# A change to a kernel

A Trainium2 kernel in Tile. Each change is traced through the code before it is run; then its result is given, and at the end why.

## The inputs

From the reference program:

~~~python
D_MODEL = 1024
BATCH = 1
SEQ = 128
DEPTH = 2
DEC_BATCH = 1
DEC_SEQ = 512
PAST_LEN = 128
GRID_W = 64
N_BRANCH = 4
BRANCH_W = D_MODEL // 2
SSM_GROUP = 16
SSM_GROUPS = BRANCH_W // SSM_GROUP
SSM_STATE = 64
FFT_GROUPS = 4
FFT_GW = BRANCH_W // FFT_GROUPS
MLA_HEADS = 8
NOPE_DIM = 64
ROPE_DIM = 32
V_DIM = BRANCH_W // MLA_HEADS
QK_DIM = NOPE_DIM + ROPE_DIM
Q_RANK = 3 * D_MODEL // 8
KV_RANK = D_MODEL // 4
ROPE_THETA = 10000.0
CONV_W = 3
D_FF = -(-8 * D_MODEL // (3 * 256)) * 256
Q_BLOCK = 128
EPS = 1e-6
OFF_SSM = 0
OFF_FFT = OFF_SSM + BRANCH_W
OFF_CQ = OFF_FFT + BRANCH_W
OFF_CKV = OFF_CQ + Q_RANK
OFF_KPE = OFF_CKV + KV_RANK
OFF_CONV = OFF_KPE + ROPE_DIM
IN_COLS = OFF_CONV + 3 * BRANCH_W
kernel_name = 'hybrid_diffusion_trunk_step'
~~~

The reference program's inputs, by name, type and shape:

~~~text
x_prompt: float32 [1, 128, 1024]
x_sample: float32 [1, 512, 1024]
cache_ckv: float32 [1, 2, 128, 256]
cache_kpe: float32 [1, 2, 128, 32]
state_ssm: float32 [1, 2, 2, 32, 64, 2]
c: float32 [1, 1024]
c_ctx: float32 [1024]
norm_mix_g: float32 [2, 1024]
norm_ffn_g: float32 [2, 1024]
w_ada: float32 [2, 1024, 6144]
b_ada: float32 [2, 6144]
w_in: float32 [2, 1024, 3232]
q_a_norm_g: float32 [2, 384]
kv_a_norm_g: float32 [2, 256]
w_uq: float32 [2, 384, 768]
w_ukv: float32 [2, 256, 1024]
q_norm_g: float32 [2, 96]
k_norm_g: float32 [2, 96]
ssm_lam_re: float32 [2, 2, 32, 64]
ssm_lam_im: float32 [2, 2, 32, 64]
ssm_log_dt: float32 [2, 2, 32]
ssm_b_re: float32 [2, 2, 32, 64, 16]
ssm_b_im: float32 [2, 2, 32, 64, 16]
ssm_c_re: float32 [2, 2, 32, 16, 64]
ssm_c_im: float32 [2, 2, 32, 16, 64]
ssm_d: float32 [2, 512]
w_glu: float32 [2, 512, 512]
conv_w: float32 [2, 3, 512]
w_branch: float32 [2, 4, 512, 1024]
w_gate: float32 [2, 1024, 4096]
b_gate: float32 [2, 4096]
w_out: float32 [2, 1024, 1024]
w_ffn_in: float32 [2, 1024, 5632]
w_ffn_out: float32 [2, 2816, 1024]
~~~

## The kernel

This version passes the check below. Parts that the changes do not touch are left out, as marked.

~~~python
import math
from contextlib import ExitStack, nullcontext
import numpy as np
import concourse.bass as bass
import concourse.tile as tile
from concourse import mybir
F32 = mybir.dt.float32
F32R = mybir.dt.float32r
AF = mybir.ActivationFunctionType
ALU = mybir.AluOpType
AX = mybir.AxisListType
PSUM = bass.MemoryType.PSUM
DRAM = bass.MemoryType.DRAM
L = 2
D = 1024
KD = 8
LAT = 512
CTX = 128
NT = LAT + CTX
HALF = NT // 2
NF = 22
NH = 8
EPS = 1e-6
TWO_PI = 2.0 * math.pi
ROUND = 12582912.0
WRAW = 3
AHEAD = 400
PACE0 = 2.0
LOOK = 4
MLOAD = 1.5
MDELAY = 4.0
MCOPY = 3.0
MURG = True
MGRP0 = 2
MGRP = 4
SLOAD = 12.0
RPACE0 = 6.0
RSTART = 8.0
NSKEW = 2
NWAIT = 1.5
FURG = True
FDELAY = 1.5
SPACE = 3.0
SLAST = 6.0
WSP = 3
MPRI = 50
WADA = 2
MFIRST = 6.0
PV_DELAY = 1.8
P_DELAY = 4500.0
FFN_ROUNDS = [(0, 8), (8, 16), (16, 22)]
V_GMIX, V_GFFN, V_BADA, V_BGATE, V_QA, V_KVA, V_GQ, V_GK, V_CONV, V_DSK, NV = (
    0, 8, 16, 64, 96, 99, 101, 102, 103, 115, 123)
def _tokens():
    lat = np.array([k * 8 + s for s in range(8) for k in range(64)])
    ctx = np.array([k * 8 + s for s in range(8) for k in range(16)])
    return lat, ctx
def _rope_cols():
    r = np.concatenate([np.arange(0, 32, 2), np.arange(1, 32, 2)])
    rs = np.concatenate([np.arange(1, 32, 2), np.arange(0, 32, 2)])
    return r, rs
def _constants():
    lat, ctx = _tokens()
    c = {}
    c["ident"] = np.eye(128)
    pos = np.arange(LAT)
    inv = 10000.0 ** (-np.arange(8) / 8.0)
# ... lines 68 to 101 left out
def _tiles(w):
    kt, n = w.shape[0] // 128, w.shape[1] // 128
    return w.reshape(kt, 128, n, 128).transpose(2, 1, 0, 3)
def _cols(v):
    return v.reshape(-1, 128).T
def pack(I):
# ... lines 108 to 131 left out
    o["wgate"] = np.stack([_tiles(I["w_gate"][l]) for l in range(L)])
    o["wout"] = np.stack([_tiles(I["w_out"][l]) for l in range(L)])
    o["wfi"] = np.stack([_tiles(I["w_ffn_in"][l]) for l in range(L)])
    o["wfo"] = np.stack([_tiles(I["w_ffn_out"][l]) for l in range(L)])
    vec = np.zeros((L, 128, NV), np.float32)
    for l in range(L):
# ... lines 138 to 166 left out
OUTS = {"yT": (128, KD, NT), "ockv": (L, 128, 2, CTX), "okpe": (L, CTX, 32), "ossm": (L, 128, 32, 2)}
def unpack(R):
    lat, ctx = _tokens()
    r, _ = _rope_cols()
# ... lines 171 to 181 left out
class Program:
    def __init__(self, tc, A, O, taps=None):
        self.tc, self.nc, self.A, self.O, self.taps = tc, tc.nc, A, O, taps or {}
        self.n = 0
        self.now = 0.0
        self.ntags = (("hh", 9), ("hl", 9))
        self.sides = []
        self.mods = {}
        self.tables = None
        self.inside = False
        self.slots = [[False, 0.0] for _ in range(2)]
    def nm(self, s):
        self.n += 1
        return f"{s}_{self.n}"
    def tap(self, name, ap):
        if name in self.taps:
            self.nc.gpsimd.dma_start(out=self.taps[name], in_=ap)
    def t(self, pool, shape, tag, dt=F32, bufs=None):
        kw = {} if bufs is None else {"bufs": bufs}
        return pool.tile(shape, dt, name=self.nm(tag), tag=tag, **kw)
    def mm(self, out, lhsT, rhs, par=1, **kw):
        n = 1
        for d in rhs.shape[1:]:
            n *= d
        self.now += (max(n / 2.4 if n >= 256 else 213.0, 0) if rhs.dtype == F32R else n / 0.6) / par + 3.0
        self.nc.tensor.matmul(out, lhsT, rhs, **kw)
    def tr(self, out, in_, ident):
        self.now += 110.0
        self.nc.tensor.transpose(out, in_, ident)
    def side(self, gen, urgent=False):
        s = {"gen": gen, "at": self.now, "done": False, "urgent": urgent}
        self.sides.append(s)
        return s
    def advance(self, s):
        assert not self.inside
        self.inside = True
        with self.tc.high_priority() if s["urgent"] else nullcontext():
            try:
                s["at"] = self.now + 1000.0 * next(s["gen"])
            except StopIteration:
                s["done"] = True
                self.sides.remove(s)
        self.inside = False
    def tick(self):
        while not self.inside:
            s = next((s for s in self.sides if s["at"] <= self.now), None)
            if s is None:
                return
            self.advance(s)
    def idle(self):
        s = min(self.sides, key=lambda s: s["at"])
        self.now = max(self.now, s["at"])
        self.advance(s)
    def need(self, *sides):
        for s in sides:
            while not s["done"]:
                self.tick()
                if not s["done"]:
                    self.idle()
    def wait(self, us):
        end = self.now + 1000.0 * us
        while True:
            self.tick()
            if not self.sides or min(s["at"] for s in self.sides) >= end:
                break
            self.idle()
        self.now = max(self.now, end)
    def acquire(self):
        while True:
            free = [(at, i) for i, (held, at) in enumerate(self.slots) if not held]
            if free and min(free)[0] <= self.now:
                break
            yield (min(free)[0] - self.now) / 1000.0 if free else 0.3
        i = min(free)[1]
        self.slots[i][0] = True
        ps = self.t(self.ps, [128, 2, 512], f"side{i}", bufs=1)
        return ps, i
    def release(self, i, us):
        self.slots[i] = [False, self.now + 1000.0 * us]
    def run(self, gen):
        out = []
        def g():
            out.append((yield from gen))
        self.need(self.side(g()))
        return out[0]
    def split(self, hi, lo, src):
        self.nc.scalar.copy(out=hi, in_=src)
        self.nc.vector.tensor_sub(out=lo, in0=src, in1=hi.bitcast(F32))
    def weights(self, dram, n):
        nc = self.nc
        with self.tc.high_priority(offset=AHEAD):
            raw = self.t(self.wp, [128, 1024], "wraw", bufs=WRAW)
            nc.sync.dma_start(out=raw[:, :n], in_=dram)
            hi = self.t(self.wp, [128, 1024], "whi", F32R, bufs=WSP)
            lo = self.t(self.wp, [128, 1024], "wlo", F32R, bufs=WSP)
            self.split(hi[:, :n], lo[:, :n], raw[:, :n])
        return hi, lo
    def main_ps(self):
        return self.t(self.ps, [128, 2, 512], "main", bufs=2)
    def gemm(self, ps, w, w0, wstep, m, xs, kts):
        for i, k in enumerate(kts):
            self.gemm_step(ps, w, w0 + i * wstep, m, xs[k], i == 0, i == len(kts) - 1)
            self.tick()
    def gemm_step(self, ps, w, a, m, x, first, last, halves=(0, 1)):
        hi, lo = w
        xh, xl = x
        for t, (ww, xx) in enumerate(((hi, xh), (lo, xh), (hi, xl))):
            for h in halves:
                self.mm(ps[:m, h, :HALF], ww[:, a:a + m], xx[:, h * HALF:(h + 1) * HALF],
                        start=(first and t == 0), stop=(last and t == 2))
    def chunk(self, dram, kt, xs):
        w = self.weights(dram.rearrange("p k m -> p (k m)"), kt * 128)
        ps = self.main_ps()
        self.gemm(ps, w, 0, 128, 128, xs, range(kt))
        return ps
    def chunk_by_halves(self, dram, kt, xs, use):
        w = self.weights(dram.rearrange("p k m -> p (k m)"), kt * 128)
        ps = self.main_ps()
        for h in range(2):
            for k in range(kt):
                self.gemm_step(ps, w, 128 * k, 128, xs[k], k == 0, k == kt - 1, (h,))
                self.tick()
            use(ps, (h,))
    def square_sums(self, ps, sqs, a, b, n, halves=(0, 1)):
        for h in halves:
            for k in range(a, b):
                j = 32 * (k % 4)
                self.mm(ps[j:j + 32, h, :HALF], self.ones[:, :32], sqs[k][:, h * HALF:(h + 1) * HALF],
                        par=b - a, start=(k < 4), stop=(k + 4 >= n), tile_position=(0, j))
    def mean_rstd(self, pool, sqs, n, count, tag, bufs=None):
        nc = self.nc
        ps, slot = yield from self.acquire()
        yield 0.9
        self.square_sums(ps, sqs, 0, n, n)
        rows = 32 * n
        yield from self.rstd(pool, ps, rows, count, (0, 1), tag, bufs)
        return ps.rearrange("p a b -> p (a b)")[:, :NT], slot
    def rstd(self, pool, ps, rows, count, halves, tag, bufs):
        nc = self.nc
        h0, n = halves[0], HALF * len(halves)
        s1 = self.t(pool, [128, NT], tag, bufs=bufs)
        nc.scalar.copy(out=s1[:rows, :n].rearrange("p (a b) -> p a b", b=HALF), in_=ps[:rows, h0:h0 + len(halves), :HALF])
        yield 1.0
        offs = [0, 128, 256, 384, 512] if n == NT else [0, 128, 192]
        m = len(offs)
        c = ps[:, halves[-1], 384:384 + 2 * m]
        for i, o in enumerate(offs):
            self.mm(c[:, 2 * i:2 * i + 2], s1[:rows, o:o + 128], self.c32[:rows, 0:2], start=True, stop=True)
        r = self.t(self.cp, [128, 2, 5], "rstd", bufs=2)
        nc.scalar.activation(out=r[:, 0, :m], in_=c.rearrange("p (a b) -> p a b", b=2)[:, :, 0],
                             func=AF.Sqrt, scale=1.0 / count, bias=self.eps)
        nc.vector.reciprocal(out=r[:, 1, :m], in_=r[:, 0, :m])
        d = self.t(pool, [128, 5, 128], tag, bufs=bufs)
        nc.vector.tensor_mul(out=d[:, :m], in0=self.ident.unsqueeze(1).to_broadcast([128, m, 128]),
                             in1=r[:, 1, :m].unsqueeze(2).to_broadcast([128, m, 128]))
        yield 1.8
        flat = ps.rearrange("p a b -> p (a b)")[:, 512 * h0:]
        for i, o in enumerate(offs):
            self.mm(flat[:, o:o + 128], self.ones, d[:, i, :], start=True, stop=True)
    def norm(self, pool, tags, groups=((0,), (1,))):
        nc = self.nc
        sqs, got, out = [], [0, 0], {}
        def feed(x, halves=(0, 1)):
            if not sqs:
                nc.scalar.activation(out=self.junk, in_=x[:, 0:1], func=AF.Sqrt, scale=0.0, bias=self.eps)
            if halves[0] == 0:
                tag, bufs = tags[len(sqs) % 2]
                sqs.append(self.t(pool, [128, NT], tag, bufs=bufs))
            o = slice(halves[0] * HALF, (halves[-1] + 1) * HALF)
            nc.scalar.activation(out=sqs[-1][:, o], in_=x[:, o], func=AF.Square)
            for h in halves:
                got[h] += 1
        def chain(halves):
            if halves[0] == 0:
                out["ps"], out["slot"] = yield from self.acquire()
                for a, b in ((0, 4), (4, 7)):
                    while min(got) < b:
                        yield 0.3
                    yield 0.9
                    self.square_sums(out["ps"], sqs, a, b, KD)
                out["begun"] = True
            while "begun" not in out or min(got[h] for h in halves) < KD:
                yield 0.3
            yield 0.9
            self.square_sums(out["ps"], sqs, KD - 1, KD, KD, halves)
            yield from self.rstd(pool, out["ps"], 128, D, halves, *tags[1])
        return feed, ([(halves, self.side(chain(halves), True)) for halves in groups], out)
    def normed(self, pool, norm, x, A, B, drams, tags, ready=None):
        nc = self.nc
        groups, out = norm
        ws = [self.weights(d.rearrange("p k m -> p (k m)"), 1024) for d in drams]
        xs = [tuple(self.t(self.xp, [128, NT], n, F32R) for n in ("xh", "xl")) for _ in range(KD)]
        pss = []
        for halves, side in groups:
            self.need(side)
            o = halves[0] * HALF
            r = out["ps"].rearrange("p a b -> p (a b)")[:, 512 * halves[0]:]
            parts = [(a, b, s) for a, b, s in ((0, HALF, 0), (HALF, LAT, 0), (LAT, NT, 1)) if a // HALF in halves]
            if len(halves) == 2:
                parts = [(0, LAT, 0), (LAT, NT, 1)]
            if not pss:
                self.wait(NWAIT)
            for k in range(KD + NSKEW):
                if k < KD:
                    if ready is not None:
                        ready(k)
                    tag, bufs = tags[k % 2]
                    t = self.t(pool, [128, NT], tag, bufs=bufs)
                    xh, xl = xs[k]
                    for a, b, s in parts:
                        nc.vector.scalar_tensor_tensor(out=t[:, a:b], in0=x[k][:, a:b], scalar=A[:, k, s:s + 1],
                                                       in1=r[:, a - o:b - o], op0=ALU.mult, op1=ALU.mult)
                    for a, b, s in parts:
                        nc.scalar.activation(out=xh[:, a:b], in_=t[:, a:b], func=AF.Identity, bias=B[:, k, s:s + 1])
                    for a, b, s in parts:
                        nc.vector.scalar_tensor_tensor(out=xl[:, a:b], in0=t[:, a:b], scalar=B[:, k, s:s + 1],
                                                       in1=xh.bitcast(F32)[:, a:b], op0=ALU.add, op1=ALU.subtract)
                    if k == KD - 1 and halves == groups[-1][0]:
                        self.release(out["slot"], 0.5)
                    self.wait(1.5 if k == 0 and not pss else 0.0)
                if not pss:
                    pss = [self.main_ps() for _ in ws]
                for c, kc in ((0, k), (1, k - NSKEW)):
                    if 0 <= kc < KD:
                        self.gemm_step(pss[c], ws[c], 128 * kc, 128, xs[kc], kc == 0, kc == KD - 1, halves)
                        self.tick()
        return xs, pss
    def setup(self, ctx):
        nc, tc, A = self.nc, self.tc, self.A
        pool = lambda name, **k: ctx.enter_context(tc.tile_pool(name=name, **k))
        self.cp = pool("const", bufs=1)
        self.xp = pool("xn", bufs=KD)
        self.wp = pool("w", bufs=3)
        self.ps = pool("ps", bufs=2, space=PSUM)
        self.dp = pool("dram", bufs=1, space=DRAM)
        cp = self.cp
        def const(name, shape):
            t = cp.tile(shape, F32, name=name)
            nc.scalar.dma_start(out=t, in_=A[name])
            return t
        cond = self.t(cp, [128, 2, 32], "rot", bufs=1)[:, 0, 0:16].rearrange("p (k s) -> p k s", s=2)
        nc.scalar.dma_start(out=cond, in_=A["cond"])
        self.vec = []
        for l in range(L):
            v = cp.tile([128, NV], F32, name=f"vec{l}")
            nc.scalar.dma_start(out=v, in_=A["vec"][l])
            self.vec.append(v)
# ... lines 429 to 431 left out
        for name, shape in late.items():
            setattr(self, name, cp.tile(shape, F32, name=name))
        self.late = list(late)
        self.junk = cp.tile([128, 1], F32, name="junk")
        self.ones = cp.tile([128, 128], F32, name="ones")
        nc.vector.memset(self.ones, 1.0)
        self.c32 = cp.tile([128, 2], F32, name="c32")
        nc.vector.memset(self.c32, 1.0 / 32.0)
        self.eps = cp.tile([128, 1], F32, name="eps")
        nc.vector.memset(self.eps, EPS)
        self.halfpi = cp.tile([128, 1], F32, name="halfpi")
        nc.vector.memset(self.halfpi, math.pi / 2)
        self.scond = cp.tile([128, KD, 38], F32, name="scond")
        nc.gpsimd.memset(self.scond, 0.0)
        nc.scalar.activation(out=self.scond[:, :, 6:8], in_=cond, func=AF.Silu)
        self.rot = [None] * L
        self.ada = [cp.tile([128, 48, 2], F32, name=f"ada{l}") for l in range(L)]
        self.mod = [cp.tile([128, 2, KD, 2], F32, name=f"mod{l}") for l in range(L)]
        d = lambda name, shape: self.dp.tile(shape, F32, name=name)
# ... lines 451 to 459 left out
    def modulation(self, l, a, t0, n, pool, early):
        nc = self.nc
        def load(t, c):
            w = self.t(pool, [128, 1024], "ada", bufs=5) if early else \
                self.t(pool, [128, 1024], "wada", bufs=WADA)
            with self.tc.high_priority(offset=0 if early else MPRI):
                nc.sync.dma_start(out=w, in_=self.A["wada"][l, a, t, c])
            return w
        w = load(t0, 0)
        if not early:
            yield MFIRST
        pm, slot = yield from self.acquire()
        for t in range(n):
            for c in range(2):
                if early and t + c > 0:
                    w = load(t0 + t, c)
                yield MLOAD if early else MDELAY
                for j in range(4):
                    self.mm(pm[32 * j:32 * j + 32, 0, :256], self.scond[:, 4 * c + j, 6 - 2 * t:38 - 2 * t],
                            w[:, 256 * j:256 * j + 256], par=4, start=(t == 0 and c == 0),
                            stop=(t == n - 1 and c == 1), tile_position=(0, 32 * j))
                if not early and t + c < n:
                    w = load(t0 + t + c, 1 - c)
        s = self.t(self.cp, [128, 256], "adas", bufs=1)
# ... lines 484 to 494 left out
    def modulations(self, l, sections, pool, early=False):
        n = MGRP0 if early else MGRP
        def run():
            for a in sections:
                for t in range(0, KD, n):
                    yield from self.modulation(l, a, t, n, pool, early)
                    for k in range(n):
                        self.mods[l, a, t + k] = True
        self.modside = self.side(run(), MURG)
    def modulated(self, l, a, t=KD - 1):
        while (l, a, t) not in self.mods:
            self.tick()
            if (l, a, t) not in self.mods:
                self.idle()
    def scale_cols(self, l, which, k0=0, k1=KD):
        v0 = (V_GMIX, V_GFFN)[which]
        self.nc.vector.scalar_tensor_tensor(
            out=self.mod[l][:, which, k0:k1], in0=self.ada[l][:, 8 + 24 * which + k0:8 + 24 * which + k1, :], scalar=1.0,
            in1=self.vec[l][:, v0 + k0:v0 + k1].unsqueeze(2).to_broadcast([128, k1 - k0, 2]), op0=ALU.add, op1=ALU.mult)
        return self.mod[l][:, which]
    def latents(self, pool, l, xs, first):
        nc, A, v = self.nc, self.A, self.vec[l]
        def low_rank(n, c0):
            raw, sq = [], []
            for i in range(n):
                ps = first[i] if c0 == 0 else self.chunk(A["win"][l, c0 + i], KD, xs)
                f = self.t(pool, [128, NT], "at")
                nc.scalar.copy(out=f.rearrange("p (a b) -> p a b", a=2), in_=ps[:, :, :HALF])
                q = self.t(pool, [128, NT], "at")
                nc.scalar.activation(out=q.rearrange("p (a b) -> p a b", a=2), in_=ps[:, :, :HALF], func=AF.Square)
                raw.append(f)
                sq.append(q)
            return raw, sq
# ... lines 528 to 543 left out
        def rotary_key(kpe):
# ... lines 545 to 555 left out
            sq = tmp[:, 384:576].rearrange("p (a b) -> p a b", a=6)
            nc.scalar.activation(out=sq, in_=kp[:, :, 0:32], func=AF.Square)
            self.sspe = self.t(pool, [128, 6], "sspe", bufs=1)
            nc.vector.tensor_reduce(out=self.sspe, in_=sq, op=ALU.add, axis=AX.X)
# ... lines 560 to 566 left out
        def q_norm(raw, sq):
            yield 1.5
            r, slot = yield from self.mean_rstd(pool, sq, 3, 384, "at")
            self.cq = []
            for i in range(3):
                f = self.t(pool, [128, NT], "at")
                nc.vector.scalar_tensor_tensor(out=f, in0=raw[i], scalar=v[:, V_QA + i:V_QA + i + 1], in1=r,
                                               op0=ALU.mult, op1=ALU.mult)
                hi, lo = self.t(pool, [128, NT], "at", F32R), self.t(pool, [128, NT], "at", F32R)
                self.split(hi, lo, f)
                self.cq.append((hi, lo))
            self.release(slot, 5.0)
        chains = [self.side(kv_norm(*low_rank(2, 0)))]
        w = self.t(self.wp, [128, 1024], "wraw", bufs=WRAW)
        nc.sync.dma_start(out=w[:, :256], in_=A["wkpe"][l].rearrange("p k m -> p (k m)"))
        ps = self.main_ps()
        for i in range(2):
            for t in range(2):
                for h in range(2):
                    for j in range(4):
                        k = 4 * i + j
                        self.mm(ps[32 * j:32 * j + 32, h, :HALF], w[:, 32 * k:32 * k + 32],
                                xs[k][t].bitcast(F32)[:, h * HALF:(h + 1) * HALF], par=4, start=(i == 0 and t == 0),
                                stop=(i == 1 and t == 1), tile_position=(0, 32 * j))
            self.tick()
        kpe = self.t(pool, [128, NT], "at")
        nc.scalar.copy(out=kpe.rearrange("p (a b) -> p a b", a=2), in_=ps[:, :, :HALF])
# ... lines 594 to 597 left out
    def keys_values(self, pk, pool, l):
        nc, A = self.nc, self.A
        wk = self.weights(A["wuk"][l].rearrange("p k m -> p (k m)"), 1024)
        wv = self.weights(A["wuv"][l].rearrange("p k m -> p (k m)"), 1024)
        self.kn = self.t(pk, [128, 6, 512], "kn", bufs=1)
        self.v = self.t(pk, [128, 6, 512], "v", bufs=1)
        ss = self.t(pool, [128, 6, 8], "ssk", bufs=1)
        for i in range(6):
            ps = self.main_ps()
            for b, (hi, lo) in enumerate((wk, wv)):
                for k in range(2):
                    ch, cl = (c[:, 128 * i:128 * i + 128] for c in self.ckv[k])
                    for t, (c, w) in enumerate(((ch, hi), (ch, lo), (cl, hi))):
                        self.mm(ps[:, b, :], c, w[:, 512 * k:512 * k + 512],
                                start=(k == 0 and t == 0), stop=(k == 1 and t == 2))
                    self.tick()
            sq = self.t(pool, [128, NH, 64], "at")
            nc.scalar.activation(out=sq.rearrange("p a b -> p (a b)"), in_=ps[:, 0, :], func=AF.Square)
            nc.vector.tensor_reduce(out=ss[:, i, :], in_=sq, op=ALU.add, axis=AX.X)
            nc.vector.tensor_copy(out=self.kn[:, i, :], in_=ps[:, 0, :])
            nc.scalar.copy(out=self.v[:, i, :], in_=ps[:, 1, :])
        nc.vector.tensor_add(out=ss, in0=ss, in1=self.sspe.unsqueeze(2).to_broadcast([128, 6, 8]))
        nc.scalar.activation(out=ss, in_=ss, func=AF.Sqrt, scale=1.0 / 96.0, bias=self.eps)
        self.rk = self.t(pk, [128, 6, 8], "rk", bufs=1)
        nc.vector.reciprocal(out=self.rk, in_=ss)
    def queries(self, pk, pool, l):
        nc, A, v = self.nc, self.A, self.vec[l]
# ... lines 625 to 627 left out
        def sums(h, sq):
            j = h % 4
            for b in range(2):
                self.mm(st[32 * j:32 * j + 32, b, :HALF], self.selq[:, h // 4, :],
                        sq[:, b * HALF:(b + 1) * HALF], start=(h < 4), stop=(h >= 4),
                        tile_position=(0, 32 * j))
        for c in range(4):
            w = self.weights(A["wuq"][l, c].rearrange("p a k m -> p (a k m)"), 768)
            for e in range(2):
                h = 2 * c + e
                ps = self.main_ps()
                self.gemm(ps, w, 384 * e, 128, 128, self.cq, range(3))
                sq = self.t(pool, [128, NT], "at")
                nc.scalar.activation(out=sq.rearrange("p (a b) -> p a b", a=2), in_=ps[:, :, :HALF], func=AF.Square)
                nc.vector.scalar_tensor_tensor(out=self.q[:, h, :].rearrange("p (a b) -> p a b", a=2),
                                               in0=ps[:, :, :HALF], scalar=v[:, V_GQ:V_GQ + 1],
# ... lines 644 to 648 left out
        def norms():
# ... lines 650 to 660 left out
            for i in range(5):
                nc.scalar.activation(out=t[:, i], in_=flat[:, 128 * i:128 * i + 128]
                                     .rearrange("p (j m) -> p m j", j=4)[:, 0:2, :], func=AF.Sqrt,
                                     scale=1.0 / 96.0, bias=self.eps)
            self.release(slot2, 1.5)
# ... lines 666 to 670 left out
    def head_operands(self, pool, l, h, ops):
# ... lines 672 to 686 left out
        gk = v[:, V_GK:V_GK + 1]
        nc.scalar.activation(out=kh.rearrange("p (a b) -> p a b", a=2), in_=pt[:, :, :384], func=AF.Copy, scale=gk)
        nc.vector.scalar_tensor_tensor(out=kl.rearrange("p (a b) -> p a b", a=2), in0=pt[:, :, :384], scalar=gk,
                                       in1=kh.bitcast(F32).rearrange("p (a b) -> p a b", a=2),
# ... lines 691 to 694 left out
    def softmax(self, pool, pp, s, h, i):
# ... lines 696 to 701 left out
        p = self.t(pp, [128, 640], "P", bufs=3)
        nc.scalar.activation(out=p[:, :nk].rearrange("p (a b) -> p a b", a=s.shape[1]), in_=s, func=AF.Exp,
                             scale=rq, bias=small[:, 1:2], accum_out=small[:, 2:3])
        nc.vector.reciprocal(out=small[:, 3:4], in_=small[:, 2:3])
        nc.vector.tensor_scalar_mul(out=p[:, :nk], in0=p[:, :nk], scalar1=small[:, 3:4])
        return p
    def attention(self, pool, pp, l, norms):
# ... lines 709 to 711 left out
        def operands():
            for h in range(NH):
                while state["s"] < {0: 5 * h - 4, 1: 5 * h - 6}[h % 2]:
                    yield 0.3
                yield from self.head_operands(pool, l, h, ops)
                ops[h, "ready"] = True
        def scores():
            while not norms["done"]:
                yield 0.3
            yield 0.5
            for n, (h, i, e) in enumerate(units):
                while (h + e, "ready") not in ops or n - state["t"] >= 3:
                    yield 0.2
                kh, kl, qh, ql = ops[h + e]
# ... lines 726 to 737 left out
        def values():
            pts, y = [], None
            for n, (h, i, e) in enumerate(units):
                while n not in ps_ready:
                    yield 0.2
                p, at = ps_ready.pop(n)
# ... lines 744 to 760 left out
                kts = range(5) if i < 4 else (5,)
                for k, kt in enumerate(kts):
                    for a in range(2):
                        self.mm(out[64 * a:64 * a + 64, :], self.v[:, kt, 64 * (h + a):64 * (h + a) + 64],
                                pts[a][:, 128 * k:128 * k + 128], par=2, start=(k == 0), stop=(k == len(kts) - 1),
                                tile_position=(0, 64 * a))
                nc.vector.tensor_copy(out=y[:, 128 * i:128 * i + 128], in_=out)
# ... lines 768 to 772 left out
    def fourier(self, pool, l, i, u, dft, dftc, before):
        nc = self.nc
        while before is not None and not before["done"]:
            yield 0.3
        yield 0.8
        V = nc.vector
# ... lines 779 to 810 left out
        A = p3[:, 0]
# ... lines 812 to 824 left out
    def conv(self, pool, l, i, xs):
        nc = self.nc
        w = [self.vec[l][:, V_CONV + 3 * i + t:V_CONV + 3 * i + t + 1] for t in range(3)]
        two = lambda ap: ap.rearrange("p (a b) -> p a b", a=2)
        ps = self.chunk(self.A["win"][l, 13 + 3 * i], KD, xs)
        h = self.t(pool, [128, NT], "ct")
        nc.scalar.copy(out=two(h), in_=ps[:, :, :HALF])
        ps = self.chunk(self.A["win"][l, 14 + 3 * i], KD, xs)
# ... lines 833 to 842 left out
        ps = self.chunk(self.A["win"][l, 15 + 3 * i], KD, xs)
        nc.vector.tensor_mul(out=two(y), in0=ps[:, :, :HALF], in1=two(y))
        nc.gpsimd.dma_start(out=self.d_br[l][2][i], in_=y)
    def ssm_tables(self, pool, l, pace):
        nc, A = self.nc, self.A
        T = lambda shape, tag, **k: self.t(pool, shape, tag, **k)
        sm = lambda tag, n=1: T([128, n, 32] if n > 1 else [128, 32], tag, bufs=1)
        V = nc.vector
# ... lines 851 to 853 left out
        dt = sm("t_dt")
        nc.scalar.activation(out=dt, in_=lam[:, 2, :], func=AF.Exp)
        th = sm("t_th", 2)
        V.tensor_mul(out=th[:, 0, :], in0=lim, in1=dt)
# ... lines 858 to 860 left out
        mag, mag8 = sm("t_mag"), sm("t_mag8")
        nc.scalar.activation(out=mag, in_=lr, func=AF.Exp)
        nc.scalar.activation(out=mag8, in_=lr, func=AF.Exp, scale=8.0)
        nc.gpsimd.dma_start(out=self.d_mag[l], in_=mag8)
        k = sm("t_k", 2)
# ... lines 866 to 870 left out
        V.scalar_tensor_tensor(out=th, in0=k, scalar=-c2, in1=th, op0=ALU.mult, op1=ALU.add)
        V.tensor_scalar(out=th, in0=th, scalar1=3.1415925, scalar2=-3.1415925, op0=ALU.min, op1=ALU.max)
        sin, cos = sm("t_sin", 2), sm("t_cos", 2)
        nc.scalar.activation(out=sin, in_=th, func=AF.Sin)
        V.scalar_tensor_tensor(out=th, in0=th, scalar=-1.0, in1=th, op0=ALU.mult, op1=ALU.max)
        nc.scalar.activation(out=cos, in_=th, func=AF.Sin, scale=-1.0, bias=self.halfpi)
        self.rot[l] = self.t(self.cp, [128, 2, 32], "rot", bufs=1)
        for i, x in enumerate((cos, sin)):
# ... lines 879 to 884 left out
        def cmul(o, a, b, shape, tmp, neg_im=False):
            t1, t2 = tmp
            V.tensor_mul(out=t1, in0=a[0], in1=b[0])
            V.tensor_mul(out=t2, in0=a[1], in1=b[1])
            V.tensor_sub(out=o[0], in0=t1, in1=t2)
            V.tensor_mul(out=t1, in0=a[0], in1=b[1])
            V.tensor_mul(out=t2, in0=a[1], in1=b[0])
            V.tensor_add(out=o[1], in0=t1, in1=t2)
# ... lines 893 to 924 left out
        for blk in range(8):
# ... lines 926 to 934 left out
            G = T([128, 2, 4, 10, 16], "t_G", bufs=1)
# ... lines 936 to 970 left out
            E = T([128, 2, 4, 8, 16], "t_E", bufs=1)
# ... lines 972 to 987 left out
    def layer_tables(self, pool, l, pace):
        yield from self.ssm_tables(pool, l, pace)
        yield from self.rotations(l, lambda: self.t(pool, [128, 2, 4, 10, 16], "t_G", bufs=1)
                                  .rearrange("p a b c d -> p (a b c d)"), 1.5 * pace, 0.0)
    def rotations(self, l, place, pace, start):
        nc, V = self.nc, self.nc.vector
        yield start
        for blk in range(8):
            buf = place()
            R = buf[:, :648].rearrange("p (c g n) -> p c g n", c=2, g=4)
# ... lines 998 to 1000 left out
            for w in (1, 2, 4, 8, 16, 32):
                m = min(w, 63 - w)
                o = R[:, :, :, w + 1:w + 1 + m]
                u = buf[:, 648:648 + 8 * m].rearrange("p (c g m) -> p c g m", c=2, g=4)
# ... lines 1005 to 1014 left out
    def ssm_block(self, pool, l, b, ycm):
        nc, V = self.nc, self.nc.vector
        T = lambda shape, tag, bufs: self.t(pool, shape, tag, bufs=bufs)
        S = lambda: self.t(pool, [128, 8, 81], "s_t", bufs=6)
# ... lines 1019 to 1027 left out
        R = T([128, 2, 8, 81], "s_R", 1)
# ... lines 1029 to 1033 left out
        M = T([128, 8, 128], "s_M", 1)
# ... lines 1035 to 1059 left out
        F = T([128, 2, 2, 4, 128], "s_EF", 1)
# ... lines 1061 to 1081 left out
        X = []
# ... lines 1083 to 1096 left out
        ps, slot = yield from self.acquire()
# ... lines 1098 to 1103 left out
        nc.scalar.activation(out=y.rearrange("p (a g) k -> p a (g k)", a=2), in_=ps[:, :, :320],
                             func=AF.Gelu_apprx_tanh)
        self.release(slot, 1.0)
        nc.gpsimd.dma_start(out=self.d_y[l][b], in_=y)
# ... lines 1108 to 1110 left out
    def glu(self, pool, l, ycm, ys):
        nc = self.nc
        out = []
        for c in range(2):
            w = self.weights(self.A["wglu"][l, c].rearrange("p a k m -> p (a k m)"), 1024)
            for e in range(2):
                k = 2 * c + e
                ps = self.main_ps()
                self.gemm(ps, w, 512 * e, 128, 128, ys, range(4))
                s = self.t(pool, [128, 8, 80], "m_s")
                nc.scalar.activation(out=s.rearrange("p t k -> p (t k)").rearrange("p (a b) -> p a b", a=2),
                                     in_=ps[:, :, :HALF], func=AF.Sigmoid)
                y = self.t(pool, [128, NT], "m_y", bufs=1)
                for a, n, o in ((0, 64, 0), (64, 16, LAT)):
# ... lines 1125 to 1131 left out
    def merges(self, pool, l, ycm, acc, xs, ssm):
# ... lines 1133 to 1138 left out
        def load(k, tiles):
            for i in tiles:
                hi, lo = yb(), yb()
                if k == 0:
                    self.split(hi, lo, ycm[i].rearrange("p t k -> p (t k)"))
                else:
                    y = lo.bitcast(F32)
                    nc.gpsimd.dma_start(out=y, in_=self.d_br[l][{1: 1, 2: 0, 3: 2}[k]][i])
                    self.split(hi, lo, y)
                ys[k].append((hi, lo))
        def gate(k, d):
            n = k * KD + d
            pg = self.chunk(self.A["wgate"][l, n], KD, xs)
            s = self.t(pool, [128, NT], "m_s")
            nc.scalar.activation(out=two(s), in_=pg[:, :, :HALF], func=AF.Sigmoid,
                                 bias=self.vec[l][:, V_BGATE + n:V_BGATE + n + 1])
            sig.append(s)
        load(1, range(4))
        gate(*order[0])
        for n, (k, d) in enumerate(order):
            if k == 0 and d == 0:
                ys[0] = self.glu(pool, l, ycm, ys[0])
            if n + 1 < len(order):
                k2, d2 = order[n + 1]
                if d2 == 0:
# ... lines 1164 to 1171 left out
            if d % 2 == 0:
                w = self.weights(self.A["wbr"][l, k, d // 2].rearrange("p a k m -> p (a k m)"), 1024)
            pp = self.main_ps()
            self.gemm(pp, w, 512 * (d % 2), 128, 128, ys[k], range(4))
            if n < KD:
                nc.vector.tensor_mul(out=two(acc[d]), in0=pp[:, :, :HALF], in1=two(s))
            else:
                nc.vector.tensor_mul(out=two(s), in0=pp[:, :, :HALF], in1=two(s))
                nc.vector.tensor_add(out=acc[d], in0=acc[d], in1=s)
            if d == KD - 1 and n + 1 < len(order):
                load(k2, range(2, 4))
        self.merged(l, acc, out, KD - 1)
        return out
    def merged(self, l, acc, out, d):
        self.tap(f"mg{l}_{d}", acc[d])
        xh = self.t(self.xp, [128, NT], "xh", F32R)
        xl = self.t(self.xp, [128, NT], "xl", F32R)
        self.split(xh, xl, acc[d])
        out.append((xh, xl))
    def residual(self, x, ps, gcol, halves=(0, 1)):
        nc = self.nc
        for h, o, p, n, s in ((0, 0, ps[:, 0, 0:HALF], HALF, 0), (1, HALF, ps[:, 1, 0:LAT - HALF], LAT - HALF, 0),
                              (1, LAT, ps[:, 1, LAT - HALF:HALF], CTX, 1)):
            if h not in halves:
                continue
            nc.vector.scalar_tensor_tensor(out=x[:, o:o + n], in0=p, scalar=gcol[:, s:s + 1], in1=x[:, o:o + n],
                                           op0=ALU.mult, op1=ALU.add)
    def mixer_in(self, l, xs, first, tables):
        nc, tc = self.nc, self.tc
        A = self.A
        with tc.tile_pool(name=f"p1a{l}", bufs=8, reuse_waits="tile") as pa:
            with tc.tile_pool(name=f"p1f{l}", bufs=4, reuse_waits="tile") as pf:
                lat = self.latents(pa, l, xs, first)
                for i in range(4):
                    self.ssm_input(pf, l, i, self.chunk(A["win"][l, 5 + i], KD, xs))
                dft = self.t(pf, [128, 2, 2, 257], "dft", bufs=1)
                nc.scalar.dma_start(out=dft, in_=A["dft"])
# ... lines 1209 to 1211 left out
                for i in range(4):
                    ps = self.chunk(A["win"][l, 9 + i], KD, xs)
                    if i > 1:
                        self.need(ff[i - 2])
# ... lines 1216 to 1219 left out
            with tc.tile_pool(name=f"p1k{l}", bufs=1, reuse_waits="tile") as pk:
                self.need(*lat)
                self.keys_values(pk, pa, l)
                norms = self.queries(pk, pa, l)
                if tables is not None:
                    self.need(self.tables)
                    tables.release()
                with tc.tile_pool(name=f"p1c{l}", bufs=3, reuse_waits="tile") as pc:
# ... lines 1228 to 1236 left out
    def ssm_input(self, pool, l, i, ps):
        nc = self.nc
        u = self.t(pool, [128, 8, 80], "ct")
        h0, h1 = ps[:, 0, :HALF], ps[:, 1, :HALF]
        nc.scalar.copy(out=u[:, 0:5, 0:64], in_=h0.rearrange("p (s k) -> p s k", k=64))
        nc.scalar.copy(out=u[:, 5:8, 0:64], in_=h1[:, 0:192].rearrange("p (s k) -> p s k", k=64))
        nc.scalar.copy(out=u[:, :, 64:80], in_=h1[:, 192:320].rearrange("p (s k) -> p s k", k=16))
        for g in range(8):
            nc.sync.dma_start(out=self.d_u[l][8 * i + g].rearrange("s c k -> c s k"), in_=u[16 * g:16 * g + 16])
    def mixer_out(self, l, xs):
        tc = self.tc
        with tc.tile_pool(name=f"p2{l}", bufs=2, reuse_waits="tile") as p:
            acc = [self.t(p, [128, NT], "acc", bufs=KD) for _ in range(KD)]
            ycm = [self.t(p, [128, 8, 80], "ycm", bufs=4) for _ in range(4)]
            def blocks():
                yield 12.0
                for b in range(4):
                    yield from self.ssm_block(p, l, b, ycm[b])
            ssm = self.side(blocks())
            if l == 0:
                self.modulations(0, (1, 2), p)
            ms = self.merges(p, l, ycm, acc, xs, ssm)
            self.need(self.modside)
            return ms
    def tail(self, l, ms):
        nc, tc, A = self.nc, self.tc, self.A
        last = l == L - 1
        with tc.tile_pool(name=f"p3{l}", bufs=3, reuse_waits="tile") as p:
            if not last:
                pt = tc.alloc_tile_pool(name=f"p3t{l}", bufs=2, side="right", reuse_waits="tile")
                self.tables = self.side(self.layer_tables(pt, l + 1, 3.0))
                self.modulations(l + 1, (0, 1, 2), pt)
            x = []
            for d in range(KD):
                t = self.t(p, [128, NT], "x", bufs=KD)
                nc.gpsimd.dma_start(out=t, in_=A["xT"][:, d, :] if l == 0 else self.d_x[d])
                x.append(t)
            self.modulated(l, 1)
            feed, norm = self.norm(p, self.ntags)
            for d in range(KD):
                def use(ps, halves=(0, 1)):
                    self.residual(x[d], ps, self.ada[l][:, 16 + d, :], halves)
                    feed(x[d], halves)
                if d < KD - 1:
                    use(self.chunk(A["wout"][l, d], KD, ms))
                else:
                    self.chunk_by_halves(A["wout"][l, d], KD, ms, use)
            self.modulated(l, 2)
            xs, first = self.normed(p, norm, x, self.scale_cols(l, 1), self.ada[l][:, 24:32, :],
                                    [A["wfi"][l, 0], A["wfi"][l, NF]], self.ntags)
            two = lambda ap: ap.rearrange("p (a b) -> p a b", a=2)
            hs = [None] * NF
            def ffn_in(f):
                pg = self.chunk(A["wfi"][l, f], KD, xs) if f else first[0]
                s = self.t(p, [128, NT], "f_s", bufs=2)
                nc.scalar.activation(out=two(s), in_=pg[:, :, :HALF], func=AF.Silu)
                pu = self.chunk(A["wfi"][l, NF + f], KD, xs) if f else first[1]
                nc.vector.tensor_mul(out=two(s), in0=pu[:, :, :HALF], in1=two(s))
                hi = self.t(p, [128, NT], "hh", F32R, bufs=9)
                lo = self.t(p, [128, NT], "hl", F32R, bufs=9)
                self.split(hi, lo, s)
                hs[f] = (hi, lo)
            nxt = 0
            for r, (f0, f1) in enumerate(FFN_ROUNDS):
                if r == len(FFN_ROUNDS) - 1 and not last:
                    self.need(self.tables)
                    self.need(self.modside)
                    pt.release()
                    feed, norm = self.norm(p, self.ntags)
                while nxt < min(f1 + 1, NF):
                    ffn_in(nxt)
                    nxt += 1
                for d in range(KD):
                    def use(ps, halves=(0, 1)):
                        self.residual(x[d], ps, self.ada[l][:, 40 + d, :], halves)
                        if r == len(FFN_ROUNDS) - 1:
                            o = slice(halves[0] * HALF, (halves[-1] + 1) * HALF)
                            y = self.O["yT"][:, d, o] if last else self.d_x[d, :, o]
                            (nc.sync if last else nc.gpsimd).dma_start(out=y, in_=x[d][:, o])
                            if not last:
                                feed(x[d], halves)
                    args = A["wfo"][l, d][:, f0:f1, :], f1 - f0, hs[f0:f1]
                    if d < KD - 1 or r < len(FFN_ROUNDS) - 1:
                        use(self.chunk(*args))
                    else:
                        self.chunk_by_halves(*args, use)
            if last:
                return None
            return self.normed(p, norm, x, self.scale_cols(l + 1, 0), self.ada[l + 1][:, 0:8, :],
                               [A["win"][l + 1, 0], A["win"][l + 1, 1]], self.ntags)
    def emit(self):
        with ExitStack() as ctx:
            self.setup(ctx)
            ctx.enter_context(self.tc.manual_schedule(engines={mybir.EngineType.PE}))
            nc, tc = self.nc, self.tc
            tables = tc.alloc_tile_pool(name="p0t", bufs=2, side="right", reuse_waits="tile")
            with tc.tile_pool(name="p0", bufs=8, reuse_waits="tile") as p:
                x = []
                for d in range(KD):
                    t = self.t(p, [128, NT], "x")
                    with self.tc.high_priority(offset=10 * AHEAD):
                        nc.sync.dma_start(out=t, in_=self.A["xT"][:, d, :])
                    x.append(t)
                tags = (("hh", 6), ("hl", 6))
                feed, norm = self.norm(p, tags, ((0, 1),))
                for d in range(KD):
                    feed(x[d])
                self.modulations(0, (0,), p, True)
                self.tables = self.side(self.ssm_tables(tables, 0, PACE0))
                def ready(k):
                    self.modulated(0, 0, min(k + LOOK, KD - 1))
                    self.scale_cols(0, 0, k, k + 1)
                xs, first = self.normed(p, norm, x, self.mod[0][:, 0], self.ada[0][:, 0:8, :],
# ... lines 1350 to 1353 left out
            for l in range(L):
# ... lines 1355 to 1357 left out
                self.mixer_in(l, xs, first, tables if l == 0 else None)
                ms = self.mixer_out(l, xs)
                r = self.tail(l, ms)
                if r is not None:
                    xs, first = r
def kernel(**inputs):
    import concourse.bacc as _bacc
    from concourse.bass_utils import run_bass_kernel_spmd as _run
    arrays = pack({k: np.asarray(v) for k, v in inputs.items()})
    nc = _bacc.Bacc("TRN2", target_bir_lowering=False, num_devices=1)
    A = {n: nc.dram_tensor(n, a.shape, mybir.dt.from_np(a.dtype), kind="ExternalInput").ap()
         for n, a in arrays.items()}
    O = {n: nc.dram_tensor(n, s, F32, kind="ExternalOutput").ap() for n, s in OUTS.items()}
    with tile.TileContext(nc) as tc:
        Program(tc, A, O).emit()
    r = _run(nc, [arrays], core_ids=[0])
    return unpack({n: r.results[0][n] for n in OUTS})
~~~

## The check

Each version is built for the chip and then run in the instruction-level simulator with its race detector on. The run must end, and the outputs must be finite and agree with the reference within bounds. A version can fail by a data race, a semaphore race, a deadlock, NaN or inf, wrong values, a read of memory that it has not written, or a refusal by the build. The simulator fills memory that was never written with NaN and refuses most reads of bytes that still belong to an earlier tile. Tile gives a tile its slot at its first write; tiles of one tag take their slots in the order in which the code first writes them, while other ready work may be reordered; a deadlock over slots is found when the kernel is built.

## Change 1, to the kernel above

~~~diff
--- before.py
+++ after.py
@@ -37,7 +37,10 @@
 RPACE0 = 6.0
 RSTART = 8.0
 NSKEW = 2
-NWAIT = 1.5
+NWAIT = 0.0
+NWAIT1 = 1.5
+RY1 = 0.8
+RY2 = 1.5
 FURG = True
 FDELAY = 1.5
 SPACE = 3.0
@@ -294,14 +297,15 @@
         ps = self.main_ps()
         self.gemm(ps, w, 0, 128, 128, xs, range(kt))
         return ps
-    def chunk_by_halves(self, dram, kt, xs, use):
-        w = self.weights(dram.rearrange("p k m -> p (k m)"), kt * 128)
-        ps = self.main_ps()
+    def chunks_by_halves(self, drams, kt, xs, uses):
+        ws = [self.weights(d.rearrange("p k m -> p (k m)"), kt * 128) for d in drams]
+        pss = [self.main_ps() for _ in drams]
         for h in range(2):
-            for k in range(kt):
-                self.gemm_step(ps, w, 128 * k, 128, xs[k], k == 0, k == kt - 1, (h,))
-                self.tick()
-            use(ps, (h,))
+            for w, ps, use in zip(ws, pss, uses):
+                for k in range(kt):
+                    self.gemm_step(ps, w, 128 * k, 128, xs[k], k == 0, k == kt - 1, (h,))
+                    self.tick()
+                use(ps, (h,))
     def square_sums(self, ps, sqs, a, b, n, halves=(0, 1)):
         for h in halves:
             for k in range(a, b):
@@ -321,7 +325,7 @@
         h0, n = halves[0], HALF * len(halves)
         s1 = self.t(pool, [128, NT], tag, bufs=bufs)
         nc.scalar.copy(out=s1[:rows, :n].rearrange("p (a b) -> p a b", b=HALF), in_=ps[:rows, h0:h0 + len(halves), :HALF])
-        yield 1.0
+        yield RY1 if len(halves) == 1 else 1.0
         offs = [0, 128, 256, 384, 512] if n == NT else [0, 128, 192]
         m = len(offs)
         c = ps[:, halves[-1], 384:384 + 2 * m]
@@ -334,7 +338,7 @@
         d = self.t(pool, [128, 5, 128], tag, bufs=bufs)
         nc.vector.tensor_mul(out=d[:, :m], in0=self.ident.unsqueeze(1).to_broadcast([128, m, 128]),
                              in1=r[:, 1, :m].unsqueeze(2).to_broadcast([128, m, 128]))
-        yield 1.8
+        yield RY2 if len(halves) == 1 else 1.8
         flat = ps.rearrange("p a b -> p (a b)")[:, 512 * h0:]
         for i, o in enumerate(offs):
             self.mm(flat[:, o:o + 128], self.ones, d[:, i, :], start=True, stop=True)
@@ -348,22 +352,22 @@
                 tag, bufs = tags[len(sqs) % 2]
                 sqs.append(self.t(pool, [128, NT], tag, bufs=bufs))
             o = slice(halves[0] * HALF, (halves[-1] + 1) * HALF)
-            nc.scalar.activation(out=sqs[-1][:, o], in_=x[:, o], func=AF.Square)
+            nc.scalar.activation(out=sqs[got[halves[0]]][:, o], in_=x[:, o], func=AF.Square)
             for h in halves:
                 got[h] += 1
         def chain(halves):
             if halves[0] == 0:
+                while min(got) < 4:
+                    yield 0.3
+                yield 0.9
                 out["ps"], out["slot"] = yield from self.acquire()
-                for a, b in ((0, 4), (4, 7)):
-                    while min(got) < b:
-                        yield 0.3
-                    yield 0.9
-                    self.square_sums(out["ps"], sqs, a, b, KD)
+                self.square_sums(out["ps"], sqs, 0, 4, KD)
                 out["begun"] = True
-            while "begun" not in out or min(got[h] for h in halves) < KD:
-                yield 0.3
-            yield 0.9
-            self.square_sums(out["ps"], sqs, KD - 1, KD, KD, halves)
+            for a, b in ((4, 6), (6, 7), (7, 8)):
+                while "begun" not in out or min(got[h] for h in halves) < b:
+                    yield 0.3
+                yield 0.5 + 0.2 * len(halves)
+                self.square_sums(out["ps"], sqs, a, b, KD, halves)
             yield from self.rstd(pool, out["ps"], 128, D, halves, *tags[1])
         return feed, ([(halves, self.side(chain(halves), True)) for halves in groups], out)
     def normed(self, pool, norm, x, A, B, drams, tags, ready=None):
@@ -380,7 +384,7 @@
             if len(halves) == 2:
                 parts = [(0, LAT, 0), (LAT, NT, 1)]
             if not pss:
-                self.wait(NWAIT)
+                self.wait(NWAIT if len(groups) > 1 else 1.5)
             for k in range(KD + NSKEW):
                 if k < KD:
                     if ready is not None:
@@ -398,7 +402,7 @@
                                                        in1=xh.bitcast(F32)[:, a:b], op0=ALU.add, op1=ALU.subtract)
                     if k == KD - 1 and halves == groups[-1][0]:
                         self.release(out["slot"], 0.5)
-                    self.wait(1.5 if k == 0 and not pss else 0.0)
+                    self.wait(NWAIT1 if k == 0 and not pss else 0.0)
                 if not pss:
                     pss = [self.main_ps() for _ in ws]
                 for c, kc in ((0, k), (1, k - NSKEW)):
@@ -1273,14 +1277,14 @@
                 x.append(t)
             self.modulated(l, 1)
             feed, norm = self.norm(p, self.ntags)
-            for d in range(KD):
-                def use(ps, halves=(0, 1)):
+            def use(d):
+                def go_on(ps, halves=(0, 1)):
                     self.residual(x[d], ps, self.ada[l][:, 16 + d, :], halves)
                     feed(x[d], halves)
-                if d < KD - 1:
-                    use(self.chunk(A["wout"][l, d], KD, ms))
-                else:
-                    self.chunk_by_halves(A["wout"][l, d], KD, ms, use)
+                return go_on
+            for d in range(KD - 2):
+                use(d)(self.chunk(A["wout"][l, d], KD, ms))
+            self.chunks_by_halves([A["wout"][l, d] for d in (6, 7)], KD, ms, [use(6), use(7)])
             self.modulated(l, 2)
             xs, first = self.normed(p, norm, x, self.scale_cols(l, 1), self.ada[l][:, 24:32, :],
                                     [A["wfi"][l, 0], A["wfi"][l, NF]], self.ntags)
@@ -1306,8 +1310,8 @@
                 while nxt < min(f1 + 1, NF):
                     ffn_in(nxt)
                     nxt += 1
-                for d in range(KD):
-                    def use(ps, halves=(0, 1)):
+                def use2(d):
+                    def go_on(ps, halves=(0, 1)):
                         self.residual(x[d], ps, self.ada[l][:, 40 + d, :], halves)
                         if r == len(FFN_ROUNDS) - 1:
                             o = slice(halves[0] * HALF, (halves[-1] + 1) * HALF)
@@ -1315,11 +1319,13 @@
                             (nc.sync if last else nc.gpsimd).dma_start(out=y, in_=x[d][:, o])
                             if not last:
                                 feed(x[d], halves)
-                    args = A["wfo"][l, d][:, f0:f1, :], f1 - f0, hs[f0:f1]
-                    if d < KD - 1 or r < len(FFN_ROUNDS) - 1:
-                        use(self.chunk(*args))
-                    else:
-                        self.chunk_by_halves(*args, use)
+                    return go_on
+                whole = KD if r < len(FFN_ROUNDS) - 1 else KD - 2
+                for d in range(whole):
+                    use2(d)(self.chunk(A["wfo"][l, d][:, f0:f1, :], f1 - f0, hs[f0:f1]))
+                if whole < KD:
+                    self.chunks_by_halves([A["wfo"][l, d][:, f0:f1, :] for d in (6, 7)], f1 - f0, hs[f0:f1],
+                                          [use2(6), use2(7)])
             if last:
                 return None
             return self.normed(p, norm, x, self.scale_cols(l + 1, 0), self.ada[l + 1][:, 0:8, :],
~~~

### Trace

1. The hunks, in order.
- Constants: NWAIT 0.0, NWAIT1 1.5, RY1 0.8, RY2 1.5. These set emission pacing.
- `chunks_by_halves`: two weight sets (tags wraw, whi, wlo, 3 slots each) and two "main" PSUM tiles (bufs=2). Order: c6 h0, c7 h0, c6 h1, c7 h1.
- `rstd`: two shorter yields for single halves.
- `feed`: writes `sqs[got[halves[0]]]` instead of `sqs[-1]`. Tags hh and hl.
- `chain`: `acquire` comes after four feeds. Group (0,4) covers both halves; groups (4,6), (6,7), (7,8) run per half, into the side tile.
- `normed`: two waits.
- `tail`: closures `use(d)` and `use2(d)`; d = 0..5 whole, d = 6 and 7 by halves, for wout and for the last wfo round.

2. Does `feed` index the right tile? Whole feeds d = 0..5: append, got[0] = d, write sqs[d], got becomes [6,6].
- c6 h0: append sqs[6], index got[0] = 6.
- c7 h0: append sqs[7], index 7, got = [8,6].
- c6 h1: no append, index got[1] = 6, x[6] columns 320:640 go into sqs[6].
- c7 h1: index 7, got = [8,8].
Every half is written once, from the matching x. In `emit`, groups ((0,1),) gives index d for each feed.

3. Does `square_sums` read an unwritten half? Chain (0,) sums k = 0..3 on both halves only after `min(got) >= 4`. For b = 6, 7, 8 the guard is `min(got[h] for h in halves) < b`, and the reads are `sqs[k][:, h*HALF:(h+1)*HALF]` for h in halves only. Chain (0,) reads sqs[7][:, 0:320] after got[0] = 8. Chain (1,) reads sqs[6][:, 320:640] after got[1] = 7. `got` is raised after the Square is emitted, so each read follows its writer in trace order and Tile adds the wait.

4. Accumulation flags in the side tile. j = 32*(k%4), `start=(k<4)`, `stop=(k+4>=8)`. Bank h, quadrant j receives k (start) and then k+4 (add). Chain (1,) waits for "begun", set after the (0,4) call has started all four quadrants of both banks. The Trainium skill, "PSUM — Partial Sum Buffer", states that a first matmul clears the written-bits of its whole bank on the quadrants it writes, so the question is whether a start lands between k and k+4.
- `rstd` for half 0 uses `c = ps[:, 0, 384:390]` and `flat[:, 0:320]`, both in bank 0, after chain (0,)'s group (7,8) has ended.
- Bank 1 may still be open then, but none of those starts touches it.
- Half 1 uses `ps[:, 1, 384:390]` and flat from column 512, both in bank 1, after its own (7,8).
No start interrupts an open group.

5. Accumulation in the two main tiles. Each `gemm_step(..., (h,))` writes `ps[:128, h, :320]`, one bank per (tile, h), with start at k = 0, t = 0 and stop at k = kt-1, t = 2. The four groups use four different banks. `residual(..., (0,))` reads bank 0 of ps6 on VectorE while TensorE writes bank 0 of ps7, a different tile and so a different bank. During c6 h1 TensorE writes bank 1 of ps6, and the half-0 read is of bank 0. Any same-bank pair of two engines within a tile is ordered by Tile.

6. Do two main tiles deadlock on 2 slots? ps6 takes the slot of ps4 and ps7 that of ps5. Those are freed by the residuals of d = 4 and 5, emitted earlier, which depend only on earlier matmuls. Afterwards `normed` takes pss[0] and pss[1], which wait for the h1 residuals of c6 and c7. Those depend on matmuls emitted inside `chunks_by_halves`, ahead in the TensorE order. PSUM use stays at 4 main banks plus 4 side banks, 8 in all.

7. Weight slots, WSP = 3. w6 and w7 are both live until their h1 matmuls.
- w6 needs the slot of w3 and w7 that of w4. Both are freed by matmuls emitted before, since `chunk(5)` has returned.
- In `normed`, ws[0] takes the slot of w5 and ws[1] that of w6, freed after c6 h1. All of those matmuls precede the first use of ws[1].
- The splits for ws carry high priority on ScalarE and VectorE. One could wait for w6's release ahead of a Square or residual, but the c6 h1 matmuls need only w6, xs and ps6. The side matmuls emitted before them need Squares. Tile assigns a slot at the first write and orders ready work first, so the split is placed after the release, and no cycle forms.
- wfo widths: kt = 6, n = 768, `a = 128*k` up to 640+128 = 768, inside the split range.

8. Slots of hh and hl (9 each) in the last FFN round, l = 0. Live hs are f = 16..21: `ffn_in(16)` ran in round 1, and 17..21 run after `norm`. That is 6 per tag, leaving 3. sqs alternate: hh gets sq0, 2, 4, 6 and hl gets sq1, 3, 5, 7.
- sq0..sq5 fill both tags to 9.
- sq6 needs sq0 freed and sq7 needs sq1 freed, both by the (0,4) sums.
- Those are emitted 900 units after got = 4. One chunk is 6×3×2 matmuls at 320/2.4+3 ≈ 136, about 4900 units, so the sums come during chunk 4 if a side slot is free. `need(self.tables)` and `need(self.modside)` precede `norm`, so no side holds one.
- During c7 h0, (0,4) is done and both (4,6) groups are done: they fire 700 units after got = 6, within c6 h0. Live: hh 6 + sq6, hl 6 + sq7.
- Chain (0,)'s `rstd` takes s1 and d from hl, giving 6+1+2 = 9 at most. s1 is also freed before d's matmuls. Chain (1,)'s s1 comes after c7 h1, when hs are free.
The count fits.

9. The wout norm, where tables and modside compete for the two side slots. `acquire` may come later than before. The tags then hold only 4 sqs each plus rstd tiles, out of 9, so no slot depends on its timing. Chain (1,) waits on "begun", and the other holders release by emission time. How long `ssm_tables` and `modulation` hold slots is in left-out lines.

10. The p0 norm: 6 slots per tag, 4 sqs each. All feeds precede any tick. The chain runs (0,4), (4,6), (6,7), (7,8) on both halves with unchanged flags, and s1 and d make 6 in hl.

11. `normed` with NWAIT = 0. `need(side)` has emitted half 0's broadcast matmuls before r is read, and `wait` only moves emission. Could an hh/hl tile `t` block chain (1,)? Each t is freed by ScalarE and VectorE work that needs only r of half 0 and an xh/xl slot. Those slots were held by ms or the earlier xs, whose last readers are earlier matmuls. `release(out["slot"])` still occurs at k = 7 of the last group.

12. Closures: `use(d)` binds d per call, and r, `last` and `feed` are read at call time inside the same round. For `last`, the yT halves `[:, d, 0:320]` and `[:, d, 320:640]` are each stored after that half's residual. Half 1 covers 320:512 and 512:640, so all 640 columns are written. The d_x stores follow the same pattern. No engine or operand is new.

13. Weighing. No fault was found in indices, flags, banks or slot counts. The riskiest new access is the read of `sqs[6]` by halves while tags hh and hl are near full. It is closed by `sqs[got[halves[0]]]`, by the guard `min(got[h] for h in halves) < b`, and by the early (0,4) sums that free slots. The remaining risk is a slot deadlock at build from the tighter weight and hl counts. The forecast is a pass.

Verdict before the run: it passes the check (chance of passing: 85 in 100).

### Result

The version passed the check.

## Why change 1 passed

A near version read memory that it had not written, or went out of bounds:

~~~text
RuntimeError: Attempt to read data for sbuf tensor hh_1301_9064 (id: 1069) accessed memory that's potentially conflicting with
  - ycm_738_4656 (line 204, 
~~~

From that version to this one:

~~~diff
--- before.py
+++ after.py
@@ -353,5 +353,5 @@
                 sqs.append(self.t(pool, [128, NT], tag, bufs=bufs))
             o = slice(halves[0] * HALF, (halves[-1] + 1) * HALF)
-            nc.scalar.activation(out=sqs[-1][:, o], in_=x[:, o], func=AF.Square)
+            nc.scalar.activation(out=sqs[got[halves[0]]][:, o], in_=x[:, o], func=AF.Square)
             for h in halves:
                 got[h] += 1
~~~

The weak place is `feed`. `chunks_by_halves` calls it in the order d=6 half 0, d=7 half 0, d=6 half 1, d=7 half 1, and a tile is appended only `if halves[0] == 0`. At the third call the list already ends in `sqs[7]`.

The deciding rule comes from the code: each half of `sqs[k]` must be written from `x[k]` before `square_sums` reads `sqs[k][:, h * HALF:(h + 1) * HALF]`. The index `sqs[got[halves[0]]]` gives 6, 7, 6, 7, so each half is written once.

The near version kept `sqs[-1]`, which gives 6, 7, 7, 7. Columns 320:640 of `sqs[6]` stay unwritten, yet `got[1]` reaches 7 and the group (6, 7) reads them. `sqs[6]` takes `tags[6 % 2]`, the tag "hh", which matches `hh_1301_9064` in the message. The stale bytes belong to `ycm_738_4656`, a tile that `mixer_out` makes in a pool that closes before `tail` opens its own. The message names neither the reader nor the list index. The differing line leaves only that half of `sqs[6]` unwritten, and its reader in the code is the group (6, 7) matmul; the `wout` norm is the first to reach it.

In the original kernel `sqs[-1]` was safe because only d=7 went by halves, so no append fell between a tile's two halves. On a chip the near version would likely sum stale bytes into the norm (not run).

The trace in hindsight. Step 2 decided it, with the indices 6, 7, 6, 7; step 3 closed the reads.

Step 8 has one false count: "During c7 h0 ... hl 6 + sq7". `sqs[7]` is appended by `feed` after the c7 h0 matmuls, so hl holds 6 during them. The bound of 9 still stands.

Step 7's claim that the split "is placed after the release" was a guess about Tile's scheduling. Step 9 rested on left-out lines of `ssm_tables` and `modulation`.

The result settles the slot-deadlock doubt of steps 7 to 9 and 13 for this build: it built and ran to the end. Behaviour on a chip is not run.

To carry over. When a change interleaves the halves of two chunks, rerun by hand every index that means "the latest tile", such as `sqs[-1]`, in the new call order. Confirm that each half of each tile is written before the counter that admits its reader is raised.
